# A change to a kernel

A Trainium2 kernel in raw Bass. Each change is traced through the code before it is run; then its result is given, and at the end why.

## The inputs

From the reference program:

~~~python
D_MODEL = 1024
BATCH = 1
SEQ = 512
DEPTH = 1
CTX_LEN = 256
GRID_W = 64
HEAD_DIM = 128
N_Q_HEADS = D_MODEL // HEAD_DIM
N_KV_HEADS = N_Q_HEADS // 4
GQA_GROUP = N_Q_HEADS // N_KV_HEADS
ROPE_AXIS_DIM = HEAD_DIM // 2
ROPE_THETA = 10000.0
Q_BLOCK = 128
CONV_DIM = D_MODEL
CONV_WIDTH = 31
PEER_HEADS = 8
PEER_N_KEYS = 128
PEER_EXPERTS = PEER_N_KEYS * PEER_N_KEYS
PEER_TOPK = 16
PEER_KEY_DIM = 256
PEER_HALF = PEER_KEY_DIM // 2
PEER_CHUNK = 128
N_MOD = 6
EPS = 1e-6
Q_W = N_Q_HEADS * HEAD_DIM
KV_W = N_KV_HEADS * HEAD_DIM
IN_SPLITS = (Q_W, Q_W + KV_W, Q_W + 2 * KV_W, Q_W + 2 * KV_W + 2 * CONV_DIM, Q_W + 2 * KV_W + 2 * CONV_DIM + D_MODEL)
IN_W = IN_SPLITS[-1] + D_MODEL
N_MIXERS = 4
HEAD_DIM_2 = 64
N_Q_HEADS_2 = D_MODEL // HEAD_DIM_2
N_KV_HEADS_2 = 4
GQA_GROUP_2 = N_Q_HEADS_2 // N_KV_HEADS_2
ATTN_Q_DIM = N_Q_HEADS_2 * HEAD_DIM_2
ATTN_KV_DIM = N_KV_HEADS_2 * HEAD_DIM_2
ATTN_IN_DIM = ATTN_Q_DIM + 2 * ATTN_KV_DIM
SWA_WINDOW = 128
def setup_inputs(seed=0):
    out = dict(first_inputs(seed))
    for name, value in second_inputs(seed + 1).items():
        if name != "x":
            out[name + "_2"] = value
    return out
def setup_inputs(seed=0):
    import zlib
    import numpy as np
    out = dict(_drawn_inputs(seed))
    spreads = {}
    factors = {'ctx': 4.949,
     'b_mod': 3.969,
     'norm1_g': 2.966,
     'q_norm_g': 8.0,
     'k_norm_g': 8.0,
     'conv_b': 8.0,
     'conv_ln_g': 3.062,
     'conv_ln_b': 8.0,
     'norm_mix_2': 5.83,
     'norm_ffn_2': 4.054,
     'swa_sinks_2': 30.808}
    for name, (base, spread) in spreads.items():
        noise = np.random.default_rng([zlib.crc32(name.encode()), seed]).standard_normal(out[name].shape)
        drawn = base * np.exp(spread * noise) if base else spread * noise
        out[name] = __import__('jax').numpy.asarray(drawn.astype(out[name].dtype))
    for name, factor in factors.items():
        out[name] = (out[name] * factor).astype(out[name].dtype)
    return out
~~~

## The kernel

This version passes the check below. Parts that the changes do not touch are left out, as marked.

~~~python
from contextlib import ExitStack
import concourse.bass as bass
from concourse import mybir
F32 = mybir.dt.float32
F32R = mybir.dt.float32r
BF16 = mybir.dt.bfloat16
U32 = mybir.dt.uint32
ACT = mybir.ActivationFunctionType
ALU = mybir.AluOpType
AX = mybir.AxisListType
P = 128
D = 1024
KT = D // P
T = 512
TT = T // P
CTX = 256
S1 = T + CTX
ST = S1 // P
NH, NKV = 8, 2
TAPS = 31
PAD = TAPS // 2
GW = T + 2 * PAD
HP = 16
PH = HP // 2
TOPK = 16
# ... lines 26 to 29 left out
EPS = 1e-6
MOD_N = 6 * KT
RAW_SLOTS = 4
MOD1 = 2 * KT
MOD2A = 3 * KT
MOD_RING = RAW_SLOTS
U = MOD1
KV = U + 2 * KT
Q = KV + 4
# ... lines 39 to 47 left out
GU = SO + KT
DN = GU + 2 * FT
PANELS = DN + FT
TOPS_AT = (13, 21, 30, 39, 49, 59, 71, 83)
RAW = RAW_SLOTS
# ... lines 53 to 58 stand in the diff
                  ("conv_b", KT), ("ln_g", KT), ("ln_b", KT), ("q_g", 1), ("k_g", 1), ("mix", KT), ("ffn", KT),
                  ("final2", KT), ("c", 2 * KT), ("sinks", NH2), ("slopes", NH2), ("ident", P), ("ones", P),
                  ("perm", P), ("iota", P), ("zero", 1)):
    SMALL[_name] = (_at, _n)
    _at += _n
SMALL_N = _at
ARENA = 20736
A_G = 0
A_CONV = A_G + KT * GW
A_K = A_CONV + KT * T
# ... lines 69 to 76 left out
A_QN = A_SIN + T
A_ROT = A_QN + 2 * T
A_VF = A_ROT + 2 * T
A_P = A_X
# ... lines 81 to 83 left out
A_FOLD = A_MOD2 + RAW_SLOTS * D
# ... lines 85 to 92 left out
A_TK = A_IJ + 64 * TOPK
# ... lines 94 to 107 left out
def build(nc, panels, mod2_d, small, xT_d, ctxT_d, rope_d, keys_d, dist_d, w_d, ge_d, out):
    with ExitStack() as ctx:
# ... lines 110 to 117 left out
        a_hi = sb("a_hi", [P, KT, T], F32R)
        a_lo = sb("a_lo", [P, KT, T], F32R)
        b_hi = sb("b_hi", [P, KT, T], F32R)
        b_lo = sb("b_lo", [P, KT, T], F32R)
        sm = sb("sm", [P, SMALL_N])
        mod = sb("mod", [P, MOD_N, 2])
        gs1 = sb("gs1", [P, KT])
        gs1c = sb("gs1c", [P, KT])
        gs2 = sb("gs2", [P, KT])
        c_act = sb("c_act", [P, KT, 2])
        token = sb("token", [P, TT + 1])
        tiny = sb("tiny", [P, 64])
        sq = sb("sq", [P, 2, T])
        rstd = sb("rstd", [P, T])
        nt = sb("nt", [P, 2, T])
        ar = sb("ar", [P, ARENA])
        ps = ctx.enter_context(nc.psum_tensor("ps", [P, 8, T], F32))
# ... lines 135 to 144 left out
        def col(name, i=0, n=1):
            at = SMALL[name][0] + i
            return sm[:, at:at + n]
        ident, ones, perm = col("ident", 0, P), col("ones", 0, P), col("perm", 0, P)
        f32 = lambda ap: ap.bitcast(F32)
        def sems(names):
            return [sem(n) for n in names.split()]
# ... lines 152 to 154 left out
        used = sem("used")
        bank_done = sem("bank_done")
        bank_free = sem("bank_free")
        small_in, x_in, ctx_in, rope_in, keys_in, dist_in, out_written = sems(
# ... lines 159 to 161 left out
        c_ready, folds, folds2, summed2, mod_done = sems("c_ready folds folds2 summed2 mod_done")
        sq_ready, sq_used, rt_ready, rstd_ready, nt_ready, nhi_ready, h_ready = sems(
            "sq_ready sq_used rt_ready rstd_ready nt_ready nhi_ready h_ready")
        x_ready = sem("x_ready")
        gate_ready, pair_done, co_mul = sems("gate_ready pair_done co_mul")
# ... lines 167 to 175 stand in the diff
        qk_ready, s_ready, s_done, soft_d, soft_e, picks, pick_ready = sems(
            "qk_ready s_ready s_done soft_d soft_e picks pick_ready")
        zeros_ready, zero_out = sems("zeros_ready zero_out")
        scattered = [sem(f"scattered{t}") for t in range(TT)]
        ge_out = [sem(f"ge_out{i}") for i in range(4)]
        wg_in = [sem(f"wg_in{i}") for i in range(4)]
        z_ready, zhi_ready, zlo_ready, y_done, y1_ready = sems("z_ready zhi_ready zlo_ready y_done y1_ready")
        v2_feat, v2_turned, v2_done = sems("v2_feat v2_turned v2_done")
        sc2, bias2, mx2, nmx2, e2, snk2, den2, rec2, pn2, pt2, ptc2, pv2, ohi2, o2 = sems(
            "sc2 bias2 mx2 nmx2 e2 snk2 den2 rec2 pn2 pt2 ptc2 pv2 ohi2 o2")
        act_done, dhi_ready, dlo_ready, y2_done, out_done = sems("act_done dhi_ready dlo_ready y2_done out_done")
        g_pad = area(A_G, KT, GW)
        conv = area(A_CONV, KT, T)
        kT = area(A_K, NKV, S1)
# ... lines 190 to 196 stand in the diff
        fold1 = nt[:, :, :].rearrange("p a b -> p (a b)").rearrange("p (s c n) -> p s c n", s=4, c=2)
        mod2_ring = area(A_MOD2, RAW, D)
        fold2 = area(A_FOLD, 8, P)
        gate_c = area(A_GATE, KT, T)
        cos, sin = area(A_COS, T), area(A_SIN, T)
        q_n = area(A_QN, 2, T)
        q_rot = area(A_ROT, 2, T)
        prob = area(A_P, TT, S1)
# ... lines 205 to 223 left out
        def r_of(g):
            return g - U if g < EV else g - U - NK
# ... lines 226 to 228 left out
        def _(sp):
# ... lines 230 to 240 left out
            def load_mod(h):
                at = slice(MOD_RING + h * RAW, MOD_RING + (h + 1) * RAW)
# ... lines 243 to 261 left out
            sp.wait_ge(zeros_ready, 1)
            for n in range(ZEROS):
                rows_ = slice(n * NK // ZEROS, (n + 1) * NK // ZEROS)
                sp.dma_start(w_d[rows_].rearrange("i j t -> j i t"),
                             rstd[:, :].unsqueeze(1).to_broadcast([P, NK // ZEROS, T])).then_inc(zero_out, 16)
            with sp.Fori((AO + RAW - KV) // 4, (GC + RAW - KV) // 4) as i:
                for u in range(4):
                    load_dyn(i, KV, u)
            def load_mod2(n, slot):
                sp.dma_start(mod2_ring[:, slot, :], mod2_d[bass.ds(n, 1)].rearrange("a p n -> (a p) n")).then_inc(mod2_in[slot], 16)
            sp.wait_ge(o_ready, NH + 2)
# ... lines 273 to 279 stand in the diff
            for n in range(2 * KT):
                load_dyn(0, GC + RAW + n, 0)
                if n in behind:
                    next_mod2(behind[n])
            for u in range(4):
                load_dyn(0, WO + RAW, u)
# ... lines 286 to 289 left out
            sp.wait_ge(h_ready, 3 * KT)
            sp.dma_start(keys, keys_d).then_inc(keys_in, 16)
# ... lines 292 to 323 left out
        def _(pe):
            def panel(g, u, bank, hi, lo, free, ready=None):
                pe.wait_ge(lo_ready, g + (1 - U))
                pe.wait_ge(bank_free, free)
                for k in range(KT):
                    if ready:
                        pe.wait_ge(ready[0], ready[1] + k + 1)
                    w_h = whi[:, u % SPLIT, k * P:(k + 1) * P]
                    w_l = wlo[:, u % SPLIT, k * P:(k + 1) * P]
                    pe.matmul(bank, w_h, hi[:, k, :], start=(k == 0), stop=False)
                    pe.matmul(bank, w_h, lo[:, k, :], start=False, stop=False)
                    last = pe.matmul(bank, w_l, hi[:, k, :], start=False, stop=(k == KT - 1))
                last.then_inc(used, 1)
            def strips(first, count, hi, lo, after=None, ready=None):
                def four(i, ready=None):
                    for u in range(4):
                        panel(i * 4 + (first + u), u, ps[:, u, :], hi, lo, i * 4 + (r_of(first) + u + 1), ready if u == 0 else None)
                        if after:
                            after(i, u)
                    if after:
                        after(i, 4)
                four(0, ready)
                if count > 4:
                    with pe.Fori(1, count // 4) as i:
                        four(i)
# ... lines 349 to 359 left out
                return after
            def mod_panel(n, src):
                for k in range(KT):
                    last = pe.matmul(ps[:, 7, 2 * n:2 * n + 2], src[:, k * P:(k + 1) * P], c_act[:, k, :],
                                     start=(k == 0), stop=(k == KT - 1))
# ... lines 365 to 371 stand in the diff
            pe.wait_ge(c_ready, 1)
            for n in range(MOD_RING):
                pe.wait_ge(landed[n], 16)
                mod_panel(n, raw[:, n, :])
            mod_sums(0)
            norm_stats(0)
            pe.wait_ge(mod_in[2], 16)
            for n in range(MOD_RING + 2 * RAW, MOD1):
# ... lines 380 to 390 left out
            def head_stats(n, slot, width=T):
                pe.wait_ge(ksq, n + 1)
                if not isinstance(n, int) or n:
                    pe.wait_ge(krt, n)
                pe.matmul(ps[:, 4, 0:width], ones, sq[:, slot, 0:width], start=True, stop=True).then_inc(kstat, 1)
            def head_rot(m, slot, normed):
                pe.wait_ge(kn, normed)
                if not isinstance(m, int) or m:
                    pe.wait_ge(ksin, m)
                pe.matmul(ps[:, 5, :], perm, q_n[:, slot, :], start=True, stop=True).then_inc(krot, 1)
            def kv_panel(u):
                g = KV + u
                pe.wait_ge(lo_ready, g + (1 - U))
                pe.wait_ge(bank_free, r_of(g) + 1)
                for k in range(KT):
                    split3(ps[:, u, :], u, k, a_hi[:, k, :], a_lo[:, k, :], k == 0, k == KT - 1)
                for k in range(KT):
                    if u == 0:
# ... lines 409 to 414 stand in the diff
                    pe.wait_ge(v_feat_ready, 4)
                else:
                    pe.wait_ge(v_done, 1)
                for s in range(ST):
                    last = pe.transpose(ps[:, 6 + s // 3, (s % 3) * P:(s % 3 + 1) * P],
                                        v_feat[:, u, s * P:(s + 1) * P], ident)
                last.then_inc(v_turned, 1)
            kv_panel(0)
            kv_panel(1)
            head_stats(0, 0)
            kv_panel(2)
            head_rot(0, 0, 1)
            head_stats(1, 1, CTX)
            kv_panel(3)
            head_stats(2, 0)
            def q_after(i, u):
# ... lines 431 to 468 stand in the diff
                for j in range(ST):
# ... lines 470 to 486 stand in the diff
                    hi, lo = (a_hi, a_lo) if u % 2 == 0 else (b_hi, b_lo)
                    panel(i * 4 + (AO + u), u, ps[:, u, :], hi, lo, i * 4 + (r_of(AO) + u + 1))
            def gate_panel(k):
                panel(GC + k, k % 4, ps[:, k % 4, :], a_hi, a_lo, r_of(GC) + k + 1)
            gate_panel(0)
            pe.wait_ge(tap_done, 5 * TAPS)
            pe.wait_ge(tap5_done, TAPS)
            pe.wait_ge(tap6_done, TAPS)
            pe.wait_ge(pool_tap, TAPS)
            for k in range(KT):
                last = pe.matmul(ps[:, 4, :], ones, conv[:, k, :], start=(k == 0), stop=(k == KT - 1))
            last.then_inc(cv_sum, 1)
            gate_panel(1)
            gate_panel(2)
            for k in range(KT):
                pe.wait_ge(cv_sq, k + 1)
                pe.matmul(ps[:, 5, :], ones, sq[:, k % 2, :], start=(k == 0), stop=(k == KT - 1)).then_inc(cv_used, 1)
# ... lines 504 to 510 stand in the diff
                panel(CO + k, k % 4, ps[:, k % 4, :], b_hi, b_lo, r_of(CO) + k + 1, (cv_ready, 0) if k == 0 else None)
                for pair in ((k,) if k < 4 else (2 * k - 4, 2 * k - 3)):
                    mod2_sums(pair, 6)
            strips(WO, KT, a_hi, a_lo, stats_after(2), (m_ready, 0))
            norm_stat(2, KT - 1)
            for pair in range(MOD2A // 2, (MOD_N - MOD1) // 2):
                mod2_sums(pair, 6)
            def key_scores(i, u):
                for v in ((u - 1,) if 0 < u < 4 else (3,) if u == 4 else ()):
# ... lines 520 to 526 left out
                    for t in range(TT):
                        last = pe.matmul(ps[:, 4 + v, t * P:(t + 1) * P], q_key[:, v % 2, t * P:(t + 1) * P],
# ... lines 529 to 559 left out
            for u in range(2):
                pe.wait_ge(v2_feat, u + 1)
                for s in range(TT):
                    last = pe.transpose(ps[:, 4 + u, s * P:(s + 1) * P], v2_feat_sb[:, u, s * P:(s + 1) * P], ident)
# ... lines 564 to 568 left out
            def swa_scores(n):
# ... lines 570 to 573 left out
                for r in range(4):
                    dst = ps[:, 2 * (n % 2) + r // 2, (r % 2) * 256 + (P if b == 0 else 0):(r % 2) * 256 + 256]
                    last = pe.matmul(dst, q2[rows_, kt * 4 + r, b * P:(b + 1) * P],
                                     k2[rows_, kt, max(b - 1, 0) * P:(b + 1) * P], start=True, stop=True)
                last.then_inc(sc2, 1)
            def swa_turn(n):
# ... lines 580 to 584 left out
                for s in tiles:
                    for r in range(4):
                        last = pe.transpose(ps[:, 4 + s, r * P:(r + 1) * P], s2[:, n % 3, r * 256 + s * P:r * 256 + (s + 1) * P], ident)
                last.then_inc(pt2, 1)
            def swa_values(n):
# ... lines 590 to 596 left out
                for s in tiles:
                    last = pe.matmul(ps[rows_, 6 + n % 2, :], v2[:, b - 1 + s, kv * HD2:(kv + 1) * HD2], p2T[:, s, :],
# ... lines 599 to 623 left out
        def _(act):
# ... lines 625 to 630 left out
            def step(i, first, u):
                hi_next(i, first, u)
                act.wait_ge(used, i * 4 + (first + u + 1))
# ... lines 634 to 644 left out
            def norm_hi(n, dst, shift, width=T):
                for k in range(KT):
                    act.wait_ge(nt_ready, n * KT + k + 1)
                    act.activation(dst[:, k, 0:width], nt[:, k % 2, 0:width], ACT.Identity, bias=shift(k)).then_inc(nhi_ready, 1)
            act.wait_ge(small_in, 16)
            c_in = col("c", 0, 2 * KT).rearrange("p (a b) -> p a b", b=2)
            act.activation(c_act[:, :, :], c_in, ACT.Silu).then_inc(c_ready, 1)
# ... lines 652 to 654 left out
            norm_sq(1, x_ctx, CTX, rstd_c)
            hi(U, 0)
            norm_hi(0, a_hi, lambda k: mod[:, k, 0:1])
            def gates(first, count, bank_of):
                with act.Fori(0, count // 4) as i:
                    for u in range(4):
# ... lines 661 to 668 stand in the diff
                act.wait_ge(kstat, n + 1)
                if not isinstance(n, int) or n:
                    act.wait_ge(kn, n)
                act.activation(rstd[:, 0:width], ps[:, 4, 0:width], ACT.Sqrt, bias=EPS, scale=1.0 / P).then_inc(krt, 1)
            hi_next(0, KV, 0)
            hi_next(0, KV, 1)
            act.wait_ge(pair_done, KT)
            act.wait_ge(used, KV + 1)
            head_sq(0, 0, ps[:, 0, :])
            hi_next(0, KV, 2)
            act.wait_ge(used, KV + 2)
            head_sq(1, 1, ps[:, 6, 0:CTX], CTX)
            head_rt(0)
            head_sq(2, 0, ps[:, 1, :])
            hi_next(0, KV, 3)
            head_rt(1, CTX)
# ... lines 685 to 731 stand in the diff
                if panel_:
                    hi_next(k // 4, GC, k % 4)
                if gate:
                    act.wait_ge(used, GC + k + 1)
                    act.wait_ge(cv_sum, 1)
                    act.activation(gate_c[:, k, :], ps[:, k % 4, :], ACT.Sigmoid).then_inc(bank_free, 1)
            def conv_act(k):
# ... lines 739 to 741 left out
                act.activation(sq[:, k % 2, :], nt[:, k % 2, :], ACT.Silu, bias=col("ln_b", k), scale=col("ln_g", k)).then_inc(cv_act, 1)
# ... lines 743 to 847 left out
            def swa_exp(n):
                o = 16 * (n % 3)
                act.wait_ge(nmx2, 2 * (n + 1))
                for r in range(4):
                    act.activation(s2[:, n % 3, r * 256:(r + 1) * 256], s2[:, n % 3, r * 256:(r + 1) * 256], ACT.Exp,
                                   bias=tiny[:, o + 4 + r:o + 5 + r], accum_out=tiny[:, o + 8 + r:o + 9 + r]).then_inc(e2, 1)
# ... lines 854 to 901 left out
        def _(dve):
# ... lines 903 to 909 left out
            def step(i, first, u):
                lo_next(i, first, u)
                dve.wait_ge(used, i * 4 + (first + u + 1))
# ... lines 913 to 916 left out
            def norm_apply(m, src, gain, shift, hi_, lo_, width=T, r=rstd[:, :]):
                def low(k):
                    dve.wait_ge(nhi_ready, m * KT + k + 1)
                    dve.scalar_tensor_tensor(lo_[:, k, 0:width], nt[:, k % 2, 0:width], shift(k), f32(hi_[:, k, 0:width]),
                                             ALU.add, ALU.subtract).then_inc(h_ready, 1)
                for k in range(KT):
                    if k >= 2:
                        low(k - 2)
                        dve.wait_ge(h_ready, m * KT + k - 1)
                    elif m:
                        dve.wait_ge(h_ready, m * KT)
                    dve.scalar_tensor_tensor(nt[:, k % 2, 0:width], src[:, k, 0:width], gain(k), r,
                                             ALU.mult, ALU.mult).then_inc(nt_ready, 1)
                low(KT - 2)
                low(KT - 1)
            def fold(chains_, sem_, base):
# ... lines 933 to 951 stand in the diff
                n, cs = last - first, src.shape[-1] // (last - first)
                dve.tensor_tensor(mod[:, first:last, 0:cs], src.rearrange("p (n c) -> p n c", c=cs),
                                  col("b_mod", first, n).unsqueeze(2).to_broadcast([P, n, cs]), ALU.add).then_inc(mod_done, 1)
                dve.wait_ge(mod_done, 1 if first == 0 else 4)
                for dst, at, c, gname in gains:
                    dve.scalar_tensor_tensor(dst[:, :], mod[:, at:at + KT, c], 1.0, col(gname, 0, KT), ALU.add, ALU.mult).then_inc(mod_done, 1)
            dve.wait_ge(used, U)
            add_bias(ps[:, 7, 0:2 * MOD1], 0, MOD1, ((gs1, KT, 0, "norm1"), (gs1c, KT, 1, "norm1")))
            dve.sem_inc(bank_free, BANKS)
            dve.sem_inc(o_ready, 2)
            dve.wait_ge(mod_done, 3)
            norm_apply(0, x, lambda k: gs1[:, k:k + 1], lambda k: mod[:, k, 0:1], a_hi, a_lo)
            def tap(tile, j, done_, n, first):
                at = slice(tile, tile + 1) if isinstance(tile, int) else bass.ds(tile, 1)
                src = g_pad[:, at, j:j + T] if isinstance(j, int) else g_pad[:, at, bass.ds(j, T)]
                w = sm[:, bass.ds(tile * TAPS + j + SMALL["conv_w"][0], 1)]
                acc = conv[:, at, :]
                if first:
                    b = sm[:, bass.ds(tile + SMALL["conv_b"][0], 1)]
                    dve.tensor_scalar(acc, src, w, b, ALU.mult, ALU.add).then_inc(done_, 1)
                else:
# ... lines 973 to 990 stand in the diff
                dve.wait_ge(krstd, n + 1)
                dve.scalar_tensor_tensor(dst, src, gain, rstd[:, 0:width], ALU.mult, ALU.mult).then_inc(kn, 1)
                dve.wait_ge(kn, n + 1)
            def head_turn(m, slot, dst):
                dve.tensor_tensor(q_rot[:, 0, :], q_n[:, slot, :], cos, ALU.mult).then_inc(kcos, 1)
                dve.wait_ge(krot, m + 1)
                dve.tensor_tensor(q_rot[:, 1, :], ps[:, 5, :], sin, ALU.mult).then_inc(ksin, 1)
                dve.wait_ge(kcos, m + 1)
# ... lines 999 to 1005 stand in the diff
            head_norm(1, ps[:, 6, 0:CTX], col("k_g"), kT[:, 0, T:S1], CTX)
            head_turn(0, 0, kT[:, 0, 0:T])
            head_norm(2, ps[:, 1, :], col("k_g"), q_n[:, 1, :])
            dve.sem_inc(bank_free, 1)
            for u in range(2):
                dve.tensor_copy(v_feat[:, u, 0:T], ps[:, 2 + u, :]).then_inc(v_feat_ready, 1)
                dve.tensor_copy(v_feat[:, u, T:S1], ps[:, 7, u * CTX:(u + 1) * CTX]).then_inc(v_feat_ready, 1)
            dve.wait_ge(v_feat_ready, 4)
            dve.sem_inc(bank_free, 2)
            head_norm(3, ps[:, 6, CTX:2 * CTX], col("k_g"), kT[:, 1, T:S1], CTX)
            head_turn(1, 1, kT[:, 1, 0:T])
            def take_values(u):
# ... lines 1018 to 1079 stand in the diff
                dve.wait_ge(gate_ready, KT + p + 1)
# ... lines 1081 to 1098 stand in the diff
            for k in range(KT):
                dve.tensor_tensor(conv[:, k, :], conv[:, k, :], nt[:, 0, :], ALU.subtract).then_inc(cv_xc, 1)
            for pair in range(3):
                fold_pair(pair)
            dve.wait_ge(cv_rt, 1)
            dve.reciprocal(rstd[:, :], rstd[:, :]).then_inc(cv_rstd, 1)
# ... lines 1105 to 1195 left out
            C = TT
# ... lines 1197 to 1202 left out
            more = area(A_TK + 2 * C * 256, TOPK)
# ... lines 1204 to 1211 left out
            def pair_tops(h):
# ... lines 1213 to 1229 left out
                for c in range(2):
                    by = i1u[:, first + c * TT:first + (c + 1) * TT, :]
# ... lines 1232 to 1352 left out
            def swa_bias(n):
# ... lines 1354 to 1362 left out
                for r in range(4):
                    h = 8 * kt + 4 * half + r
                    at = P if b == 0 else 0
# ... lines 1366 to 1386 left out
            def swa_lo(n):
# ... lines 1388 to 1390 left out
                at = slice(b * P, (b + 1) * P)
# ... lines 1392 to 1474 left out
def kernel(**inputs):
# ... lines 1476 to 1511 left out
    perm = np.zeros((P, P), f)
    for d in range(P):
        first = d % half < quarter
# ... lines 1515 to 1524 left out
        "q_g": tiles(a["q_norm_g"][0]), "k_g": tiles(a["k_norm_g"][0]), "mix": tiles(a["norm_mix_2"][0]),
# ... lines 1526 to 1544 left out
~~~

## The check

Each version is built for the chip and then run in the instruction-level simulator with its race detector on. The run must end, and the outputs must be finite and agree with the reference within bounds. A version can fail by a data race, a semaphore race, a deadlock, NaN or inf, wrong values, a read of memory that it has not written, or a refusal by the build. The simulator fills memory that was never written with NaN and refuses most reads of bytes that still belong to an earlier tile.

## Change 1, to the kernel above

~~~diff
--- before.py
+++ after.py
@@ -53,6 +53,7 @@
 SPLIT = 2
 BANKS = 4
 ZEROS = 32
+ATT = NH * TT
 SMALL = {}
 _at = 0
 for _name, _n in (("b_mod", MOD_N), ("norm1", KT), ("norm2", KT), ("final1", KT), ("conv_w", KT * TAPS),
@@ -167,9 +168,10 @@
         pad_ready, tap_done, tap5_done, tap6_done, pool_mul, pool_tap = sems(
             "pad_ready tap_done tap5_done tap6_done pool_mul pool_tap")
         ksq, kstat, krt, krstd, kn, krot, kcos, ksin, k_done = sems("ksq kstat krt krstd kn krot kcos ksin k_done")
+        qn_ready, qsq, qstat, qrt, qrec, qscale = sems("qn_ready qsq qstat qrt qrec qscale")
         v_feat_ready, v_turned, v_done = sems("v_feat_ready v_turned v_done")
-        qs_ready, sc_ready, top_ready, mx_ready, p_ready, rs_ready, pn_ready, pt_ready, pt_done, pv_ready, ohi_ready, o_ready = sems(
-            "qs_ready sc_ready top_ready mx_ready p_ready rs_ready pn_ready pt_ready pt_done pv_ready ohi_ready o_ready")
+        sc_ready, top_ready, mx_ready, p_ready, rs_ready, pn_ready, pt_ready, pt_done, pv_ready, ohi_ready, o_ready = sems(
+            "sc_ready top_ready mx_ready p_ready rs_ready pn_ready pt_ready pt_done pv_ready ohi_ready o_ready")
         cv_sum, cv_mu, cv_xc, cv_sq, cv_used, cv_rt, cv_rstd, cv_t, cv_act, cv_hi, cv_ready = sems(
             "cv_sum cv_mu cv_xc cv_sq cv_used cv_rt cv_rstd cv_t cv_act cv_hi cv_ready")
         mhi_ready, m_ready = sems("mhi_ready m_ready")
@@ -190,7 +192,7 @@
         v_tok = area(A_V, ST, 2 * P)
         qT = area(A_Q, NH, T)
         v_feat = area(A_VF, NKV, S1)
-        q_slot = nt
+        q_scale = tiny[:, 16:16 + NH * TT]
         x_ctx = area(A_XCTX, KT, CTX)
         rstd_c = area(A_XCTX + KT * CTX, CTX)
         mod_panels = area(A_MOD, MOD1 - MOD_RING, D)
@@ -273,7 +275,7 @@
             for n in range(4):
                 load_mod2(n, n)
             def next_mod2(pair):
-                sp.wait_ge(folds2, (pair + 1) * 2 * KT)
+                sp.wait_ge(folds2, (pair + 1) * KT)
                 for n in (2 * pair + 4, 2 * pair + 5):
                     load_mod2(n, n % 4)
             behind = {1: 0, 2: 1, 3: 2, 7: 3, 8: 4, 9: 5, 10: 6, 11: 7, 12: 8, 13: 9, 14: 10, 15: 11}
@@ -365,7 +367,7 @@
                 last.then_inc(used, 1)
             def mod_sums(h):
                 for n in range(MOD_RING + h * RAW, MOD_RING + (h + 1) * RAW):
-                    pe.wait_ge(folds, (n - MOD_RING + 1) * 2 * KT)
+                    pe.wait_ge(folds, ((n - MOD_RING) // 2 + 1) * 2 * KT)
                     for c in range(2):
                         last = pe.matmul(ps[:, 7, 2 * n + c:2 * n + c + 1], fold1[:, n % 4, c, :], ones[:, 0:1], start=True, stop=True)
                     last.then_inc(used, 1)
@@ -409,6 +411,17 @@
                         pe.wait_ge(h_ready, KT + k + 1)
                     last = split3(ps[:, 6 + u // 2, u % 2 * CTX:(u % 2 + 1) * CTX], u, k, b_hi[:, k, 0:CTX], b_lo[:, k, 0:CTX], k == 0, k == KT - 1)
                 last.then_inc(used, 1)
+            def q_rot(h):
+                pe.wait_ge(qn_ready, h + 1)
+                pe.wait_ge(ksin, h + 2)
+                pe.matmul(ps[:, 5, :], perm, q_n[:, h % 2, :], start=True, stop=True).then_inc(krot, 1)
+            def q_stats(h):
+                pe.wait_ge(qsq, h + 1)
+                if h == 0:
+                    pe.wait_ge(krt, 4)
+                for t in range(TT):
+                    last = pe.matmul(ps[:, 4, h * TT + t:h * TT + t + 1], sq[:, h % 2, t * P:(t + 1) * P], ones[:, 0:1], start=True, stop=True)
+                last.then_inc(qstat, 1)
             def turn_values(u):
                 if u == 0:
                     pe.wait_ge(kn, 4)
@@ -431,38 +444,40 @@
                 h = i * 4 + u
                 if u == 4:
                     return
-                if not isinstance(h, int) or h:
-                    head_rot(h, u % 2, h + 3)
-                if isinstance(h, int) and h == 0:
+                if h == 0:
                     head_stats(3, 1, CTX)
-                else:
-                    head_stats(h + 3, (u + 1) % 2)
-                if isinstance(h, int) and 2 <= h < 4:
+                if h == 1:
+                    head_rot(1, 1, 4)
+                if h:
+                    q_rot(h - 1)
+                    q_stats(h - 1)
+                if 2 <= h < 4:
                     turn_values(h - 2)
-            strips(Q, NH, a_hi, a_lo, q_after)
-            head_rot(NH, 0, NH + 3)
-            head_stats(NH + 3, 1)
-            head_rot(NH + 1, 1, NH + 4)
+            for h in range(NH):
+                panel(Q + h, h, ps[:, h % 4, :], a_hi, a_lo, r_of(Q) + h + 1)
+                q_after(h // 4, h % 4)
+            q_rot(NH - 1)
+            q_stats(NH - 1)
             pe.wait_ge(v_done, NKV)
             pe.wait_ge(bank_free, r_of(AO) + 4)
-            def att_scores(i, s):
-                hu, t = s // TT % 2, s % TT
-                b = 2 * (t % 2)
-                if t == 0:
-                    pe.wait_ge(qs_ready, i * 2 + (s // TT + 1))
-                pe.matmul(ps[:, b, :], q_slot[:, hu, t * P:(t + 1) * P], kT[:, hu, 0:T], start=True, stop=True)
-                pe.matmul(ps[:, b + 1, 0:CTX], q_slot[:, hu, t * P:(t + 1) * P], kT[:, hu, T:S1], start=True,
+            def att_scores(n):
+                i, hu, t = n // (2 * TT), n // TT % 2, n % TT
+                h, b = i + NH // 2 * hu, 2 * (t % 2)
+                if n == 0:
+                    pe.wait_ge(k_done, 2 + NH)
+                if n >= 2:
+                    pe.wait_ge(p_ready, n - 1)
+                pe.matmul(ps[:, b, :], qT[:, h, t * P:(t + 1) * P], kT[:, hu, 0:T], start=True, stop=True)
+                pe.matmul(ps[:, b + 1, 0:CTX], qT[:, h, t * P:(t + 1) * P], kT[:, hu, T:S1], start=True,
                           stop=True).then_inc(sc_ready, 1)
-            def att_step(i, s, ahead=True):
-                n = i * (2 * TT) + s
-                hu, t = s // TT, s % TT
+            def att_step(n):
+                i, hu, t = n // (2 * TT), n // TT % 2, n % TT
                 pe.wait_ge(pn_ready, n + 1)
                 for j in range(ST):
                     last = pe.transpose(ps[:, 4 + j // 3, (j % 3) * P:(j % 3 + 1) * P], prob[:, t, j * P:(j + 1) * P], ident)
                 last.then_inc(pt_ready, 1)
-                if ahead:
-                    pe.wait_ge(p_ready, n + 2)
-                    att_scores(i, s + 3)
+                if n + 3 < ATT:
+                    att_scores(n + 3)
                 pe.wait_ge(pt_done, n + 1)
                 if t == 0:
                     pe.wait_ge(o_ready, i * 2 + (hu + 1))
@@ -470,17 +485,10 @@
                     last = pe.matmul(ps[:, 6 + hu, t * P:(t + 1) * P], v_tok[:, j, hu * P:(hu + 1) * P], probT[:, t % 2, j, :],
                                      start=(j == 0), stop=(j == ST - 1))
                 last.then_inc(pv_ready, 1)
-            att_scores(0, 0)
-            att_scores(0, 1)
-            pe.wait_ge(p_ready, 1)
-            att_scores(0, 2)
-            for s in range(2 * TT):
-                att_step(0, s)
-            with pe.Fori(1, NH // 2 - 1) as i:
-                for s in range(2 * TT):
-                    att_step(i, s)
-            for s in range(2 * TT):
-                att_step(NH // 2 - 1, s, s + 3 < 2 * TT)
+            for n in range(3):
+                att_scores(n)
+            for n in range(ATT):
+                att_step(n)
             pe.wait_ge(o_ready, NH + 2)
             with pe.Fori(0, 2 * KT // 4) as i:
                 for u in range(4):
@@ -504,7 +512,7 @@
             for k in range(3, KT):
                 gate_panel(k)
             def mod2_sums(pair, bank):
-                pe.wait_ge(folds2, (pair + 1) * 2 * KT)
+                pe.wait_ge(folds2, (pair + 1) * KT)
                 for n in (2 * pair, 2 * pair + 1):
                     pe.matmul(ps[:, bank, n:n + 1], fold2[:, n % 8, :], ones[:, 0:1], start=True, stop=True).then_inc(summed2, 1)
             for k in range(KT):
@@ -661,8 +669,14 @@
                         step(i, first, u)
                         if u % 2:
                             act.activation(sq[:, u // 2, :], ps[:, bank_of(u), :], ACT.Sigmoid).then_inc(gate_ready, 1)
-            gates(U, 2 * KT, lambda u: u)
-            norm_hi(1, b_hi, lambda k: mod[:, k, 1:2], CTX)
+            for n in range(2 * KT):
+                step(n // 4, U, n % 4)
+                if n % 2:
+                    act.activation(sq[:, n // 2 % 2, :], ps[:, n % 4, :], ACT.Sigmoid).then_inc(gate_ready, 1)
+                if n >= KT:
+                    k = n - KT
+                    act.wait_ge(nt_ready, KT + k + 1)
+                    act.activation(b_hi[:, k, 0:CTX], nt[:, k % 2, 0:CTX], ACT.Identity, bias=mod[:, k, 1:2]).then_inc(nhi_ready, 1)
             def head_sq(n, slot, src, width=T):
                 act.activation(sq[:, slot, 0:width], src, ACT.Square).then_inc(ksq, 1)
             def head_rt(n, width=T):
@@ -685,47 +699,61 @@
             act.wait_ge(kn, 2)
             head_sq(3, 1, ps[:, 6, CTX:2 * CTX], CTX)
             head_rt(2)
-            def q_step(i, u):
-                step(i, Q, u)
-                head_sq(None, u % 2, ps[:, u, :])
-                head_rt(i * 4 + (u + 3), CTX if isinstance(i, int) and i * 4 + u == 0 else T)
-            for u in range(4):
-                q_step(0, u)
-            with act.Fori(1, NH // 4) as i:
-                for u in range(4):
-                    q_step(i, u)
-            head_rt(NH + 3)
-            def att_exp(i, s):
-                t = s % TT
-                act.wait_ge(mx_ready, i * (2 * TT) + (s + 1))
+            for h in range(NH):
+                step(h // 4, Q, h % 4)
+                act.wait_ge(krot, h + 1)
+                act.wait_ge(kcos, h + 1)
+                act.activation(q_n[:, h % 2, :], ps[:, h % 4, :], ACT.Copy, scale=col("q_g")).then_inc(qn_ready, 1)
+                if h < 2:
+                    act.wait_ge(kstat, 3 + h)
+                else:
+                    act.wait_ge(qstat, h - 1)
+                act.activation(sq[:, h % 2, :], ps[:, h % 4, :], ACT.Square).then_inc(qsq, 1)
+                act.wait_ge(qn_ready, h + 1)
+                act.wait_ge(qsq, h + 1)
+                act.sem_inc(bank_free, 1)
+                if h == 0:
+                    head_rt(3, CTX)
+            act.wait_ge(qstat, NH)
+            act.activation(q_scale, ps[:, 4, 0:NH * TT], ACT.Sqrt, bias=EPS, scale=1.0 / P).then_inc(qrt, 1)
+            def att_exp(n):
+                t = n % TT
+                h = n // (2 * TT) + NH // 2 * (n // TT % 2)
+                if n == 0:
+                    act.wait_ge(qscale, 1)
+                act.wait_ge(mx_ready, n + 1)
+                if n >= TT:
+                    act.wait_ge(pt_ready, n - TT + 1)
                 act.activation(prob[:, t, :], ps[:, 2 * (t % 2):2 * (t % 2) + 2, :].rearrange("p a b -> p (a b)")[:, 0:S1],
-                               ACT.Exp, bias=tiny[:, t:t + 1], scale=P ** -0.5, accum_out=tiny[:, 8 + t:9 + t]).then_inc(p_ready, 1)
+                               ACT.Exp, bias=tiny[:, t:t + 1], scale=q_scale[:, h * TT + t:h * TT + t + 1],
+                               accum_out=tiny[:, 8 + t:9 + t]).then_inc(p_ready, 1)
+            def att_norm(n):
+                t = n % TT
+                act.wait_ge(rs_ready, n + 1)
+                act.activation(prob[:, t, :], prob[:, t, :], ACT.Copy, scale=tiny[:, 12 + t:13 + t]).then_inc(pn_ready, 1)
             def att_out(m, h, hu):
                 act.wait_ge(pv_ready, (m + 1) * TT)
-                act.activation(b_hi[:, bass.ds(h, 1), :] if not isinstance(h, int) else b_hi[:, h, :], ps[:, 6 + hu, :],
-                               ACT.Copy).then_inc(ohi_ready, 1)
-            def att_step(i, s, ahead=True):
-                n = i * (2 * TT) + s
-                hu, t = s // TT, s % TT
-                if ahead:
-                    att_exp(i, s + 1)
+                act.activation(b_hi[:, h, :], ps[:, 6 + hu, :], ACT.Copy).then_inc(ohi_ready, 1)
+            def att_step(n):
+                i, hu, t = n // (2 * TT), n // TT % 2, n % TT
+                if n + 2 < ATT:
+                    att_exp(n + 2)
                 act.wait_ge(pt_ready, n + 1)
-                if not isinstance(n, int) or n >= 2:
+                if n >= 2:
                     act.wait_ge(pv_ready, n - 1)
                 act.activation(probT[:, t % 2, :, :].rearrange("p (a s) n -> p a s n", a=2),
                                ps[:, 4:6, 0:3 * P].rearrange("p a (s n) -> p a s n", n=P), ACT.Copy).then_inc(pt_done, 1)
+                if n + 1 < ATT:
+                    att_norm(n + 1)
                 if t == 0 and hu:
                     att_out(i * 2, i, 0)
-                elif t == 0 and (not isinstance(i, int) or i):
+                elif t == 0 and i:
                     att_out(i * 2 - 1, i + (NH // 2 - 1), 1)
-            att_exp(0, 0)
-            for s in range(2 * TT):
-                att_step(0, s)
-            with act.Fori(1, NH // 2 - 1) as i:
-                for s in range(2 * TT):
-                    att_step(i, s)
-            for s in range(2 * TT):
-                att_step(NH // 2 - 1, s, s + 1 < 2 * TT)
+            att_exp(0)
+            att_exp(1)
+            att_norm(0)
+            for n in range(ATT):
+                att_step(n)
             att_out(NH - 1, NH - 1, 1)
             gates(AO, 2 * KT, lambda u: u - 1)
             def gate_step(k, panel_=True, gate=True):
@@ -933,19 +961,20 @@
                 count = len(chains_)
                 for k in range(KT):
                     for c, (dst, src, cond) in enumerate(chains_):
-                        w, by = src[:, k * P:(k + 1) * P], c_act[:, k, cond:cond + 1]
+                        w, by = src[:, :, k * P:(k + 1) * P], c_act[:, k, cond:cond + 1]
                         if k == 0:
                             dve.tensor_scalar(dst, w, by, None, ALU.mult).then_inc(sem_, 1)
                         else:
                             dve.wait_ge(sem_, base + ((k - 1) * count + c + 1))
                             dve.scalar_tensor_tensor(dst, w, by, dst, ALU.mult, ALU.add).then_inc(sem_, 1)
             dve.wait_ge(c_ready, 1)
-            for n in range(MOD_RING, MOD_RING + 2 * RAW):
+            for n in range(MOD_RING, MOD_RING + 2 * RAW, 2):
                 if n % 4 == 0:
                     dve.wait_ge(mod_in[n // 4 - 1], 16)
                 if n >= MOD_RING + RAW:
-                    dve.wait_ge(used, n - RAW + 1)
-                fold([(fold1[:, n % 4, c, :], mod_panels[:, n - MOD_RING, :], c) for c in range(2)], folds, (n - MOD_RING) * 2 * KT)
+                    dve.wait_ge(used, n - RAW + 2)
+                at = slice(n - MOD_RING, n - MOD_RING + 2)
+                fold([(fold1[:, n % 4:n % 4 + 2, c, :], mod_panels[:, at, :], c) for c in range(2)], folds, (n - MOD_RING) * KT)
             norm_rstd(0)
             norm_rstd(1, rstd_c)
             def add_bias(src, first, last, gains):
@@ -973,18 +1002,35 @@
                     dve.wait_ge(done_, n)
                     dve.scalar_tensor_tensor(acc, src, w, acc, ALU.mult, ALU.add).then_inc(done_, 1)
             dve.wait_ge(pad_ready, 1)
-            with dve.Fori(0, 2) as i:
-                for u in range(KT):
-                    if u % 2:
-                        p = i * (KT // 2) + u // 2
-                        dve.wait_ge(used, i * KT + (U + u + 1))
-                        dve.wait_ge(gate_ready, p + 1)
-                        dve.tensor_tensor(g_pad[:, bass.ds(p, 1), PAD:PAD + T], sq[:, u // 2 % 2, :], ps[:, (u - 1) % 4, :],
-                                          ALU.mult).then_inc(pair_done, 1)
-                        dve.wait_ge(pair_done, p + 1)
-                        dve.sem_inc(bank_free, 2)
-                        for j in range(u // 2 * 8, min(u // 2 * 8 + 8, TAPS)):
-                            tap(i, j, tap_done, i * TAPS + j, j == 0)
+            def ctx_low(k):
+                dve.wait_ge(nhi_ready, KT + k + 1)
+                dve.scalar_tensor_tensor(b_lo[:, k, 0:CTX], nt[:, k % 2, 0:CTX], mod[:, k, 1:2], f32(b_hi[:, k, 0:CTX]),
+                                         ALU.add, ALU.subtract).then_inc(h_ready, 1)
+            def ctx_norm(k):
+                if k >= 2:
+                    dve.wait_ge(h_ready, KT + k - 1)
+                else:
+                    dve.wait_ge(h_ready, KT)
+                dve.scalar_tensor_tensor(nt[:, k % 2, 0:CTX], x_ctx[:, k, :], gs1c[:, k:k + 1], rstd_c, ALU.mult, ALU.mult).then_inc(nt_ready, 1)
+            for p in range(KT):
+                dve.wait_ge(used, U + 2 * p + 2)
+                dve.wait_ge(gate_ready, p + 1)
+                dve.tensor_tensor(g_pad[:, p, PAD:PAD + T], sq[:, p % 2, :], ps[:, 2 * p % 4, :], ALU.mult).then_inc(pair_done, 1)
+                dve.wait_ge(pair_done, p + 1)
+                dve.sem_inc(bank_free, 2)
+                i, first = p // 4, p % 4 * 8
+                for j in range(first, min(first + 4, TAPS)):
+                    tap(i, j, tap_done, i * TAPS + j, j == 0)
+                if p >= 4:
+                    if p > 4:
+                        ctx_low(2 * p - 9)
+                    ctx_norm(2 * p - 8)
+                for j in range(first + 4, min(first + 8, TAPS)):
+                    tap(i, j, tap_done, i * TAPS + j, j == 0)
+                if p >= 4:
+                    ctx_low(2 * p - 8)
+                    ctx_norm(2 * p - 7)
+            ctx_low(KT - 1)
             def head_norm(n, src, gain, dst, width=T):
                 dve.wait_ge(krt, n + 1)
                 dve.reciprocal(rstd[:, 0:width], rstd[:, 0:width]).then_inc(krstd, 1)
@@ -999,7 +1045,6 @@
                 dve.wait_ge(ksin, m + 1)
                 dve.tensor_tensor(dst, q_rot[:, 0, :], q_rot[:, 1, :], ALU.add).then_inc(k_done, 1)
                 dve.wait_ge(k_done, m + 1)
-            norm_apply(1, x_ctx, lambda k: gs1c[:, k:k + 1], lambda k: mod[:, k, 1:2], b_hi, b_lo, CTX, rstd_c)
             dve.wait_ge(rope_in, 16)
             head_norm(0, ps[:, 0, :], col("k_g"), q_n[:, 0, :])
             dve.sem_inc(bank_free, 1)
@@ -1018,62 +1063,60 @@
                 dve.wait_ge(v_turned, u + 1)
                 dve.tensor_copy(v_tok[:, :, u * P:(u + 1) * P].rearrange("p (a s) n -> p a s n", a=2),
                                 ps[:, 6:8, 0:3 * P].rearrange("p a (s n) -> p a s n", n=P)).then_inc(v_done, 1)
-            def q_step(i, u):
-                head_norm(i * 4 + (u + 4), ps[:, u, :], col("q_g"), q_n[:, u % 2, :])
-                dve.sem_inc(bank_free, 1)
-                head_turn(i * 4 + (u + 2), u % 2, qT[:, bass.ds(i * 4 + u, 1), :])
-            for u in range(4):
-                q_step(0, u)
-                if u < 2:
-                    take_values(u)
-            with dve.Fori(1, NH // 4) as i:
-                for u in range(4):
-                    q_step(i, u)
-            def att_queries(h, hu):
-                dve.tensor_copy(q_slot[:, hu, :], qT[:, bass.ds(h, 1), :] if not isinstance(h, int) else qT[:, h, :]).then_inc(qs_ready, 1)
-            def att_max(i, s):
-                n = i * (2 * TT) + s
-                t = s % TT
+            for h in range(NH):
+                dve.wait_ge(qn_ready, h + 1)
+                head_turn(h + 2, h % 2, qT[:, h, :])
+                for j in range(4 * h, min(4 * h + 4, TAPS)):
+                    tap(2, j, tap_done, j + 2 * TAPS, j == 0)
+                if h < 2:
+                    take_values(h)
+            dve.wait_ge(qrt, 1)
+            dve.reciprocal(q_scale, q_scale).then_inc(qrec, 1)
+            dve.wait_ge(qrec, 1)
+            dve.tensor_scalar(q_scale, q_scale, P ** -0.5, None, ALU.mult).then_inc(qscale, 1)
+            def att_max(n):
+                t = n % TT
+                h = n // (2 * TT) + NH // 2 * (n // TT % 2)
                 dve.wait_ge(sc_ready, n + 1)
                 dve.tensor_reduce(tiny[:, 4 + t:5 + t], ps[:, 2 * (t % 2):2 * (t % 2) + 2, :].rearrange("p a b -> p (a b)")[:, 0:S1],
                                   AX.X, ALU.max).then_inc(top_ready, 1)
                 dve.wait_ge(top_ready, n + 1)
-                dve.tensor_scalar(tiny[:, t:t + 1], tiny[:, 4 + t:5 + t], -(P ** -0.5), None, ALU.mult).then_inc(mx_ready, 1)
+                if n == 0:
+                    dve.wait_ge(qscale, 1)
+                if n >= TT:
+                    dve.wait_ge(p_ready, n - TT + 1)
+                dve.scalar_tensor_tensor(tiny[:, t:t + 1], tiny[:, 4 + t:5 + t], -1.0, q_scale[:, h * TT + t:h * TT + t + 1],
+                                         ALU.mult, ALU.mult).then_inc(mx_ready, 1)
             def att_lo(m, h, hu):
                 dve.wait_ge(ohi_ready, m + 1)
-                at = bass.ds(h, 1) if not isinstance(h, int) else slice(h, h + 1)
-                dve.tensor_tensor(b_lo[:, at, :], ps[:, 6 + hu, :].unsqueeze(1), f32(b_hi[:, at, :]), ALU.subtract).then_inc(o_ready, 1)
-            def att_step(i, s, ahead=True, more=True):
-                n = i * (2 * TT) + s
-                hu, t = s // TT, s % TT
+                dve.tensor_tensor(b_lo[:, h, :], ps[:, 6 + hu, :], f32(b_hi[:, h, :]), ALU.subtract).then_inc(o_ready, 1)
+            def att_recip(n):
+                t = n % TT
                 dve.wait_ge(p_ready, n + 1)
+                if n >= TT:
+                    dve.wait_ge(pn_ready, n - TT + 1)
                 dve.reciprocal(tiny[:, 12 + t:13 + t], tiny[:, 8 + t:9 + t]).then_inc(rs_ready, 1)
-                dve.wait_ge(rs_ready, n + 1)
-                dve.tensor_scalar(prob[:, t, :], prob[:, t, :], tiny[:, 12 + t:13 + t], None, ALU.mult).then_inc(pn_ready, 1)
-                if t == 0 and hu == 0:
-                    att_queries(i + NH // 2, 1)
-                elif t == 0 and more:
-                    att_queries(i + 1, 0)
-                if ahead:
-                    att_max(i, s + 2)
-                if not isinstance(n, int) or n < TAPS:
-                    tap(2, n, tap_done, n + 2 * TAPS, isinstance(n, int) and n == 0)
-                    tap(6, n, tap6_done, n, isinstance(n, int) and n == 0)
+            def att_step(n):
+                i, hu, t = n // (2 * TT), n // TT % 2, n % TT
+                if n + 1 < ATT:
+                    att_recip(n + 1)
+                if n < TAPS:
+                    tap(3, n, tap_done, n + 3 * TAPS, n == 0)
+                if n + 3 < ATT:
+                    att_max(n + 3)
+                if n < TAPS:
+                    tap(6, n, tap6_done, n, n == 0)
                 if t == 1 and hu:
                     att_lo(i * 2, i, 0)
-                elif t == 1 and (not isinstance(i, int) or i):
+                elif t == 1 and i:
                     att_lo(i * 2 - 1, i + (NH // 2 - 1), 1)
             dve.memset(rstd[:, :], 0.0).then_inc(zeros_ready, 1)
-            att_queries(0, 0)
-            att_max(0, 0)
-            att_max(0, 1)
-            for s in range(2 * TT):
-                att_step(0, s)
-            with dve.Fori(1, NH // 2 - 1) as i:
-                for s in range(2 * TT):
-                    att_step(i, s)
-            for s in range(2 * TT):
-                att_step(NH // 2 - 1, s, s + 2 < 2 * TT, False)
+            for n in range(3):
+                att_max(n)
+                if n == 1:
+                    att_recip(0)
+            for n in range(ATT):
+                att_step(n)
             att_lo(NH - 1, NH - 1, 1)
             for p in range(KT):
                 dve.wait_ge(used, AO + 2 * p + 2)
@@ -1081,18 +1124,16 @@
                 dve.tensor_tensor(merged[:, p, :], sq[:, p % 2, :], ps[:, 2 * p % 4 + 1, :], ALU.mult).then_inc(co_mul, 1)
                 dve.wait_ge(co_mul, p + 1)
                 dve.sem_inc(bank_free, 2)
-                for n in range(4):
-                    for j in (p % 4 * 8 + 2 * n, p % 4 * 8 + 2 * n + 1):
-                        if j < TAPS:
-                            tap(3 + p // 4, j, tap_done, (3 + p // 4) * TAPS + j, j == 0)
-                    if p * 4 + n < TAPS:
-                        tap(5, p * 4 + n, tap5_done, p * 4 + n, p * 4 + n == 0)
+                for j in range(4 * p, min(4 * p + 4, TAPS)):
+                    tap(4, j, tap_done, 4 * TAPS + j, j == 0)
+                    tap(5, j, tap5_done, j, j == 0)
             def fold_pair(pair):
                 if pair >= 4:
                     dve.wait_ge(summed2, 2 * (pair - 3))
                 for n in (2 * pair, 2 * pair + 1):
                     dve.wait_ge(mod2_in[n % 4], (n // 4 + 1) * 16)
-                fold([(fold2[:, n % 8, :], mod2_ring[:, n % 4, :], 0) for n in (2 * pair, 2 * pair + 1)], folds2, pair * 2 * KT)
+                n = 2 * pair
+                fold([(fold2[:, n % 8:n % 8 + 2, :], mod2_ring[:, n % 4:n % 4 + 2, :], 0)], folds2, pair * KT)
             dve.wait_ge(cv_sum, 1)
             dve.tensor_scalar(nt[:, 0, :], ps[:, 4, :], 1.0 / D, None, ALU.mult).then_inc(cv_mu, 1)
             dve.wait_ge(cv_mu, 1)
~~~

### Trace

1. The diff, in order.
   - Adds `ATT` = 32. Adds semaphores `qn_ready … qscale` and drops `qs_ready`. `q_scale` = tiny columns 16:48 replaces `q_slot`.
   - `folds2` and `folds` thresholds change with two-panel folds.
   - PE gets `q_rot`, `q_stats` (banks 5 and 4), an unrolled Q loop, and attention indexed by n (banks 0–3 scores, 4–5 transposes, 6–7 values).
   - ACT merges the U gates with the context `norm_hi`, scales Q itself, releases Q banks by `sem_inc(bank_free, 1)`, and takes over `att_norm`.
   - DVE folds two panels, merges the U pairs with `ctx_norm`/`ctx_low`, moves taps, computes `q_scale`, and runs attention with new look-ahead.

2. Folds. Does the count still match?
   - A call has 2 chains × 8 k = 16 increments for two panels. The bases are (n−4)·8 = 0, 16, 32, 48.
   - `mod_sums` waits ((n−4)//2+1)·16: 16 for n=4,5 and 64 for n=10,11.
   - Reusing slots 0,1 at n=8 waits `used` ≥ 6. That is four `mod_panel` increments plus the sums of n=4,5, the last readers.
   - `fold2` gives 8 increments per pair, matching `(pair + 1) * KT`; both ring slots are awaited. The operands remain SBUF on DVE. This closes.

3. U phase, ACT side, first half.
   - `for n in range(2 * KT)` runs n = 0..15 with KT = 8. `step` waits for panel U+n.
   - Only odd n issues the Sigmoid with `.then_inc(gate_ready, 1)`. Thus gate_ready becomes 1, 2, 3, 4 at n = 1, 3, 5, 7, and 5 only at n = 9.
   - On DVE, p = 0..3 wait `used` ≥ U+2p+2 and gate_ready ≥ p+1, which are 1..4. They multiply, release two banks and run the taps of tile 0 (8, 8, 8, 7).
   - Reuse of an sq slot is covered: panel n waits for the release of pair n//2−2. The first half runs through.

4. U phase, n = 8. Who raises nt_ready for the first new wait?
   - ACT at n = 8 waits for panel U+8 in `step`. The index is even, so no gate is issued.
   - `if n >= KT:` holds with k = 0, so ACT executes `act.wait_ge(nt_ready, KT + k + 1)`, which needs 9.
   - `norm_apply(0, …)` issued eight increments on nt_ready, so the value is 8. The ninth belongs to `ctx_norm(0)`.

5. Where does DVE issue `ctx_norm(0)`?
   - The call is `ctx_norm(2 * p - 8)` under `if p >= 4`, so index 0 belongs to p = 4.
   - That iteration begins with `dve.wait_ge(used, U + 2 * p + 2)`, which is U+10, and `dve.wait_ge(gate_ready, p + 1)`, which is 5.
   - Every instruction of p = 4, including the four taps before `ctx_norm(0)`, comes after those waits in DVE's stream.
   - gate_ready 5 comes from ACT's Sigmoid at n = 9, which follows the n = 8 wait in ACT's own stream.
   - ACT waits for nt_ready 9 from DVE, and DVE waits for gate_ready 5 from ACT. The Trainium skill's big-picture page gives each engine its own instruction stream, synchronised only by semaphores; its PSUM page calls the ScalarE and VectorE queues strict FIFO. Neither stream can pass its blocked wait.

6. Can another increment break this circle?
   - The removed `norm_apply(1, …)` was the earlier source of nt_ready 9..16, after the whole pair loop. ACT then ran `norm_hi(1, …)` only after all sixteen gate steps, so gates did not depend on it.
   - Printed increments of nt_ready are in `norm_apply` and `ctx_norm`. A later `norm_apply` stands after the U loop on DVE and cannot issue.
   - gate_ready in the U phase is raised only by the printed Sigmoid; `gates(AO, …)` comes later in ACT's stream.
   - Some Pool lines are left out, but the norm and gate thresholds count exactly these DVE and ACT increments, KT per norm and one per pair. An extra source would break the counts already used for m = 0 and p = 0..3.
   - The circle stands on every schedule.

7. Would the rest of the interleave be fine beyond it?
   - n = 9, k = 1 would need nt_ready 10 from `ctx_norm(1)` at the end of p = 4. That follows gate 5, which n = 9 issues before its norm wait.
   - n = 10, k = 2 needs `ctx_norm(2)` at p = 5, which waits gate_ready 6 from n = 11. The same inversion recurs at n = 10, 12 and 14.

8. Q phase: does `bank_free` keep one meaning with two releasing engines?
   - 20 increments precede KV; DVE adds 1, 1 and 2 there. Panel Q+1 waits for 22, meant as bank 1's release after `head_norm(2, …)`.
   - ACT's first `sem_inc` follows used Q+1, krot 1, kcos 1, kstat 3. None of these states kn 3, so ACT's increment could stand in for DVE's second.
   - This is a possible semaphore race, but it lies after the U phase.
   - The other Q waits agree: `q_rot(h)` needs ksin h+2, the q_n rewrite needs krot and kcos h+1, and the sq rewrite at h ≥ 2 needs qstat h−1.

9. Attention.
   - Scores n reuse banks after p_ready n−1. prob is rewritten after pt_ready n−3, and the bias columns after p_ready n−3.
   - At step n, DVE's reciprocal n+1 needs exp n+1, already issued by ACT one step earlier. The look-ahead has no circle.
   - `q_scale` is written through qrt, qrec and qscale before its first reads.

10. Weighing. The fault met first is the circle between ACT at n = 8 and DVE at p = 4; it is certain. The `bank_free` ambiguity at panel Q+1 is only possible and lies behind it. The forecast is a deadlock in the U phase: gate_ready at 4, nt_ready at 8.

Verdict before the run: it deadlocks (chance of passing: 4 in 100).

### Result

The version deadlocked.

~~~text
DeadlockException: Deadlock detected!
simulate(): machine quiescent with 8 timeline(s) still parked — deadlock:
  Core 0: ACT waits for DVE, DVE waits for ACT.
  The program has branches, so an instruction said to be still to come may never run.
  Core 0: ACT is stuck at I-5298 (Activation, kernel.py:679): nt_ready (Sem132) is 8 and must be >= 9. DVE I-7640 (TensorScalarPtr, kernel.py:1014) would add 1, but comes 6 instructions after I-7629, where DVE is stuck; 31 more instructions would add to it.
  Core 0: DVE is stuck at I-7629 (TensorTensor, kernel.py:1018): gate_ready (Sem136) is 4 and must be >= 5. ACT I-5303 (Activation, kernel.py:675) would add 1, but comes 3 instructions after I-5298, where ACT is stuck; 7 more instructions would add to it.
  Core 0: SP is stuck at I-13435 (FusedRegOps, just before kernel.py:239): lo_ready (Sem105) is 10 and must be >= 11. PL I-11647 (TensorTensor, kernel.py:1485) adds 1 on each pass of its loop, and PL is stuck in that loop at I-11655; 185 more instructions would add to it.
  Core 0: PL is stuck at I-11655 (TensorTensor, kernel.py:1485): hi_ready (Sem104) is 10 and must be >= 11. ACT I-5301 (Activation, kernel.py:636) would add 1, but comes 2 instructions after I-5298, where ACT is stuck; 171 more instructions would add to it.
  Core 0: PE is stuck at I-902 (EventSemaphore, just before kernel.py:335): lo_ready (Sem105) is 10 and must be >= 11. PL I-11647 (TensorTensor, kernel.py:1485) adds 1 on each pass of its 
~~~

## Trying a fix

Steps 4 to 7 found it: ACT holds at nt_ready 8 of 9, DVE at gate_ready 4 of 5; the printed message is cut in its PE line. Each context norm must follow its pair's gate. Step 8's `bank_free` ambiguity also needs ACT's first release ordered after DVE's 24.

~~~diff
--- before.py
+++ after.py
@@ -670,12 +670,14 @@
                         if u % 2:
                             act.activation(sq[:, u // 2, :], ps[:, bank_of(u), :], ACT.Sigmoid).then_inc(gate_ready, 1)
+            def ctx_hi(k):
+                act.wait_ge(nt_ready, KT + k + 1)
+                act.activation(b_hi[:, k, 0:CTX], nt[:, k % 2, 0:CTX], ACT.Identity, bias=mod[:, k, 1:2]).then_inc(nhi_ready, 1)
             for n in range(2 * KT):
                 step(n // 4, U, n % 4)
                 if n % 2:
                     act.activation(sq[:, n // 2 % 2, :], ps[:, n % 4, :], ACT.Sigmoid).then_inc(gate_ready, 1)
-                if n >= KT:
-                    k = n - KT
-                    act.wait_ge(nt_ready, KT + k + 1)
-                    act.activation(b_hi[:, k, 0:CTX], nt[:, k % 2, 0:CTX], ACT.Identity, bias=mod[:, k, 1:2]).then_inc(nhi_ready, 1)
+                if n > KT:
+                    ctx_hi(n - KT - 1)
+            ctx_hi(KT - 1)
             def head_sq(n, slot, src, width=T):
                 act.activation(sq[:, slot, 0:width], src, ACT.Square).then_inc(ksq, 1)
@@ -712,4 +714,6 @@
                 act.wait_ge(qn_ready, h + 1)
                 act.wait_ge(qsq, h + 1)
+                if h == 0:
+                    act.wait_ge(bank_free, r_of(Q) + 4)
                 act.sem_inc(bank_free, 1)
                 if h == 0:
~~~

Context tile k now follows ACT step k+9, so tiles 0, 2, 4 and 6 come after gates 5 to 8, and the last follows the loop; DVE's order then meets every wait. In the Q phase ACT's first release waits for 24, all of it from DVE and none dependent on that release. The counts stay the same. The main risk is a later fault in the new attention order or in left-out Pool lines and aliased areas. Chance of passing: 77 in 100.

The patched version passed the check.

The run confirms that both cures together pass; the patched version was not run on a chip. It cures the circle and keeps the interleave, with the last context tile after the loop. The `bank_free` hunk was not proven alone; it gives up overlap of `head_rt(3, CTX)` with DVE's value copies. "Each context norm must follow its pair's gate" holds only for the DVE order `ctx_norm(2 * p - 8)`; moving those norms earlier is the other place.

## Why change 1 failed

The deciding rule is the code's wait order, with the Trainium skill: ScalarE and VectorE queues are strict FIFO. A chip would hang too, as neither engine can pass its wait. Before the change, ACT ran `norm_hi(1, …)` after all sixteen gate steps and DVE ran `norm_apply(1, …)` after the whole pair loop, so no gate stood behind a context norm.

The trace in hindsight. The forecast was right. Steps 4 and 5 decided it, and both hold.

The result settles step 6's question whether an unseen increment could break the circle: none did. The failing run settled nothing on attention or the `folds2` folds, which stand later; the waits on `folds` stand before the U phase and were met. The patched version ran through all of them and passed.

The possible second fault of step 8 was never run by itself. An increment that a wait did not count is safe when ordered after the wait or after the counted ones; ACT's first release at h = 0 was ordered after neither for panel Q+1. In the patched version `act.wait_ge(bank_free, r_of(Q) + 4)` asks for 20 + 4 = 24, so DVE's releases come first, and ACT's later releases follow in its own order.

To carry over. When two loops on different engines are interleaved so that each waits for the other, list for each trip of the merged part, the first and the last included, which value each wait needs and which instruction in the other stream raises it, and check that this one does not stand behind a wait on the first engine's later work.
